# Interleaving the value projection, first attention scores and start of the attention output projection, with a new PSUM bank plan

A Trainium2 kernel in raw Bass, reviewed for correctness before it was run.

## The reference

~~~python
import jax, jax.numpy as jnp
from jax import lax
import numpy as np
D_MODEL = 1024
BATCH = 1
SEQ = 512
DEPTH = 2
CHUNK = 64
LEFT_CHUNKS = 8
BAND = LEFT_CHUNKS + 1
N_HEADS = 16
HEAD_DIM = D_MODEL // N_HEADS
D_ATT = N_HEADS * HEAD_DIM
REL_CLIP = 128
N_REL = 2 * REL_CLIP + 1
D_RNN = ((4 * D_MODEL // 3 + 127) // 128) * 128
RNN_BLOCKS = 16
RNN_BLOCK_DIM = D_RNN // RNN_BLOCKS
CONV_WIDTH = 4
LRU_C = 8.0
D_FF = ((8 * D_MODEL // 3 + 127) // 128) * 128
EPS = 1e-6
IN_SPLITS = (D_RNN, 2 * D_RNN, 2 * D_RNN + D_ATT, 2 * D_RNN + 2 * D_ATT,
             2 * D_RNN + 3 * D_ATT, 2 * D_RNN + 3 * D_ATT + D_MODEL)
D_IN = 2 * D_RNN + 3 * D_ATT + 2 * D_MODEL
kernel_name = "hybrid_rglru_chunkattn_macaron"
def rms_norm(x, g):
    xf = x.astype(jnp.float32)
    ms = jnp.mean(xf * xf, axis=-1, keepdims=True)
    return (xf * lax.rsqrt(ms + EPS) * g.astype(jnp.float32)).astype(x.dtype)
def swiglu(h, w_gate, w_up, w_down):
    return (jax.nn.silu(h @ w_gate) * (h @ w_up)) @ w_down
def causal_depthwise_conv(x, w, b):
    S = x.shape[1]
    xp = jnp.pad(x, ((0, 0), (CONV_WIDTH - 1, 0), (0, 0)))
    out = b
    for j in range(CONV_WIDTH):
        out = out + xp[:, j:j + S] * w[j]
    return out
def block_diag_linear(x, w, b):
    B, S, _ = x.shape
    xb = x.reshape(B, S, RNN_BLOCKS, RNN_BLOCK_DIM)
    return jnp.einsum('bshi,hij->bshj', xb, w).reshape(B, S, D_RNN) + b
def rg_lru(x, w_a, b_a, w_x, b_x, lam):
    r = jax.nn.sigmoid(block_diag_linear(x, w_a, b_a).astype(jnp.float32))
    i = jax.nn.sigmoid(block_diag_linear(x, w_x, b_x).astype(jnp.float32))
    log_a = -LRU_C * r * jax.nn.softplus(-lam.astype(jnp.float32))
    a = jnp.exp(log_a)
    inp = jnp.sqrt(-jnp.expm1(2.0 * log_a)) * (i * x.astype(jnp.float32))
    def combine(left, right):
        a_l, b_l = left
        a_r, b_r = right
        return a_l * a_r, a_r * b_l + b_r
    _, h = lax.associative_scan(combine, (a, inp), axis=1)
    return h.astype(x.dtype)
def rel_bias_index():
    q_pos = np.arange(CHUNK)[:, None]
    k_pos = np.arange(BAND * CHUNK)[None, :] - LEFT_CHUNKS * CHUNK
    return np.clip(q_pos - k_pos, -REL_CLIP, REL_CLIP) + REL_CLIP
def chunked_attention(q, k, v, rel_table):
    B, S, H, Dh = q.shape
    N = S // CHUNK
    qc = q.reshape(B, N, CHUNK, H, Dh)
    pad = ((0, 0), (LEFT_CHUNKS, 0), (0, 0), (0, 0), (0, 0))
    kp = jnp.pad(k.reshape(B, N, CHUNK, H, Dh), pad)
    vp = jnp.pad(v.reshape(B, N, CHUNK, H, Dh), pad)
    band_idx = np.arange(N)[:, None] + np.arange(BAND)[None, :]
    kb = kp[:, band_idx].reshape(B, N, BAND * CHUNK, H, Dh)
    vb = vp[:, band_idx].reshape(B, N, BAND * CHUNK, H, Dh)
    valid = np.repeat(band_idx >= LEFT_CHUNKS, CHUNK, axis=1)
    bias = rel_table.astype(jnp.float32)[:, rel_bias_index()]
    s = jnp.einsum('bnqhd,bnkhd->bhnqk', qc, kb).astype(jnp.float32) * (HEAD_DIM ** -0.5)
    s = s + bias[None, :, None]
    s = jnp.where(valid[None, None, :, None, :], s, -1e30)
    p = jax.nn.softmax(s, axis=-1).astype(v.dtype)
    o = jnp.einsum('bhnqk,bnkhd->bnqhd', p, vb)
    return o.reshape(B, S, H * Dh)
def setup_inputs(seed: int = 0) -> dict:
    key = jax.random.key(seed)
    ks = jax.random.split(key, 32)
    nrm = lambda k, shape, scale: jax.random.normal(k, shape, jnp.float32) * scale
    gain = lambda k, shape: 1.0 + 0.02 * jax.random.normal(k, shape, jnp.float32)
    u = jax.random.uniform(ks[9], (DEPTH, D_RNN), jnp.float32, minval=0.9, maxval=0.999)
    a0 = u ** (1.0 / LRU_C)
    return {
        "x": nrm(ks[0], (BATCH, SEQ, D_MODEL), 1.0),
        "norm_ffn1": gain(ks[1], (DEPTH, D_MODEL)),
        "ffn1_w_gate": nrm(ks[2], (DEPTH, D_MODEL, D_FF), D_MODEL ** -0.5),
        "ffn1_w_up": nrm(ks[3], (DEPTH, D_MODEL, D_FF), D_MODEL ** -0.5),
        "ffn1_w_down": nrm(ks[4], (DEPTH, D_FF, D_MODEL), D_FF ** -0.5),
        "norm_mix": gain(ks[5], (DEPTH, D_MODEL)),
        "w_in": nrm(ks[6], (DEPTH, D_MODEL, D_IN), D_MODEL ** -0.5),
        "gate_bias": nrm(ks[7], (DEPTH, 2 * D_MODEL), 0.01),
        "conv_w": nrm(ks[8], (DEPTH, CONV_WIDTH, D_RNN), CONV_WIDTH ** -0.5),
        "conv_b": nrm(ks[10], (DEPTH, D_RNN), 0.01),
        "rg_w_a": nrm(ks[11], (DEPTH, RNN_BLOCKS, RNN_BLOCK_DIM, RNN_BLOCK_DIM), RNN_BLOCK_DIM ** -0.5),
        "rg_b_a": nrm(ks[12], (DEPTH, D_RNN), 0.01),
        "rg_w_x": nrm(ks[13], (DEPTH, RNN_BLOCKS, RNN_BLOCK_DIM, RNN_BLOCK_DIM), RNN_BLOCK_DIM ** -0.5),
        "rg_b_x": nrm(ks[14], (DEPTH, D_RNN), 0.01),
        "rg_lambda": jnp.log(a0) - jnp.log1p(-a0),
        "w_up_a": nrm(ks[15], (DEPTH, D_RNN, D_MODEL), D_RNN ** -0.5),
        "q_gain": gain(ks[16], (DEPTH, HEAD_DIM)),
        "k_gain": gain(ks[17], (DEPTH, HEAD_DIM)),
        "rel_table": nrm(ks[18], (DEPTH, N_HEADS, N_REL), 0.1),
        "w_up_b": nrm(ks[19], (DEPTH, D_ATT, D_MODEL), D_ATT ** -0.5),
        "w_out": nrm(ks[20], (DEPTH, D_MODEL, D_MODEL), D_MODEL ** -0.5),
        "norm_ffn2": gain(ks[21], (DEPTH, D_MODEL)),
        "ffn2_w_gate": nrm(ks[22], (DEPTH, D_MODEL, D_FF), D_MODEL ** -0.5),
        "ffn2_w_up": nrm(ks[23], (DEPTH, D_MODEL, D_FF), D_MODEL ** -0.5),
        "ffn2_w_down": nrm(ks[24], (DEPTH, D_FF, D_MODEL), D_FF ** -0.5),
    }
def reference(x, norm_ffn1, ffn1_w_gate, ffn1_w_up, ffn1_w_down, norm_mix, w_in, gate_bias,
              conv_w, conv_b, rg_w_a, rg_b_a, rg_w_x, rg_b_x, rg_lambda, w_up_a,
              q_gain, k_gain, rel_table, w_up_b, w_out,
              norm_ffn2, ffn2_w_gate, ffn2_w_up, ffn2_w_down):
    B, S, _ = x.shape
    for l in range(DEPTH):
        x = x + 0.5 * swiglu(rms_norm(x, norm_ffn1[l]), ffn1_w_gate[l], ffn1_w_up[l], ffn1_w_down[l])
        h = rms_norm(x, norm_mix[l])
        proj = h @ w_in[l]
        xr, yr, q, k, v, g_a, g_b = jnp.split(proj, IN_SPLITS, axis=-1)
        hr = rg_lru(causal_depthwise_conv(xr, conv_w[l], conv_b[l]),
                    rg_w_a[l], rg_b_a[l], rg_w_x[l], rg_b_x[l], rg_lambda[l])
        y_a = (jax.nn.gelu(yr) * hr) @ w_up_a[l]
        qh = rms_norm(q.reshape(B, S, N_HEADS, HEAD_DIM), q_gain[l])
        kh = rms_norm(k.reshape(B, S, N_HEADS, HEAD_DIM), k_gain[l])
        vh = v.reshape(B, S, N_HEADS, HEAD_DIM)
        y_b = chunked_attention(qh, kh, vh, rel_table[l]) @ w_up_b[l]
        gates = jnp.concatenate([g_a, g_b], axis=-1) + gate_bias[l]
        gate_a = jax.nn.sigmoid(gates[..., :D_MODEL])
        gate_b = jax.nn.sigmoid(gates[..., D_MODEL:])
        x = x + (gate_a * y_a + gate_b * y_b) @ w_out[l]
        x = x + 0.5 * swiglu(rms_norm(x, norm_ffn2[l]), ffn2_w_gate[l], ffn2_w_up[l], ffn2_w_down[l])
    return x
_drawn_inputs = setup_inputs
def setup_inputs(seed=0):
    import zlib
    import numpy as np
    out = dict(_drawn_inputs(seed))
    spreads = {}
    factors = {'norm_ffn1': 4.392,
     'norm_mix': 5.79,
     'gate_bias': 8.0,
     'rg_b_a': 23.293,
     'rg_b_x': 8.0,
     'q_gain': 8.0,
     'k_gain': 8.0,
     'rel_table': 7.362,
     'norm_ffn2': 4.984,
     'conv_b': 3.129}
    for name, (base, spread) in spreads.items():
        noise = np.random.default_rng([zlib.crc32(name.encode()), seed]).standard_normal(out[name].shape)
        drawn = base * np.exp(spread * noise) if base else spread * noise
        out[name] = __import__('jax').numpy.asarray(drawn.astype(out[name].dtype))
    for name, factor in factors.items():
        out[name] = (out[name] * factor).astype(out[name].dtype)
    return out
~~~

## The kernel before

This version passed the check below.

Parts that the change does not touch are left out, as marked.

~~~python
from contextlib import ExitStack
import numpy as np
import concourse.bass as bass
from concourse import mybir
F32, F32R = mybir.dt.float32, mybir.dt.float32r
ACT, ALU = mybir.ActivationFunctionType, mybir.AluOpType
P = 128
D, S, DEPTH = 1024, 512, 2
HEADS, HD, CHUNK = 16, 64, 64
REL_CLIP, CONV, LRU_C, EPS = 128, 4, 8.0, 1e-6
RNN = ((4 * D // 3 + P - 1) // P) * P
RB = RNN // 16
FF = ((8 * D // 3 + P - 1) // P) * P
KD, KR, KF, KS = D // P, RNN // P, FF // P, S // P
PAIR = 2 * P
TURNS = FF // PAIR
SLOTS, AHEAD = 4, 3
CW = 4 * PAIR
XR0, YR0, Q0 = 0, RNN, 2 * RNN
K0, V0, G0 = Q0 + D, Q0 + 2 * D, Q0 + 3 * D
BANDS = [(m, g, k) for m in range(KR) for g in range(2) for k in (m - 1, m, m + 1) if 0 <= k < KR]
BPC = CW // P
RG_CHUNKS = -(-len(BANDS) // BPC)
# ... lines 24 to 27 left out
UP_A = [G11A, G11A, G11B, G11B]
XR_CHUNKS = (KR // 2) * len(G8) + 1
FFN_CHUNKS = TURNS * 4 + (KD // 2) * len(G22)
MIX_CHUNKS = 2 * XR_CHUNKS + RG_CHUNKS + sum(map(len, UP_A)) + 2 * KD + 2 * KD + KD + KD + KD
CHUNKS = 2 * FFN_CHUNKS + MIX_CHUNKS
BEFORE_ATTENTION = FFN_CHUNKS + MIX_CHUNKS - 2 * KD
PAR, NPAR = {}, 0
# ... lines 35 to 38 left out
RELW = 2 * REL_CLIP + 1
RELPAD = 3 * P - 1
RELROW = 5 * P
TURNED = [(4, 0, KS * P, (0,)), (5, KS * P, KS * P, (1, 3)), (7, 2 * KS * P, 2 * P, (2,))]
HALF_LN2 = 0.5 * float(np.log(2.0))
TINY = 1e-37
PER_TURN = {"hi_made": 4, "lo_made": 4, "chunk_begun": 4, "for_dve": 4, "silu_made": 2, "to_split": 2,
            "split_hi": 2, "split_lo": 2,
            **{f"bank_read{b}": 1 for b in range(4)}, **{f"raw_loaded{s}": 16 for s in range(SLOTS)}}
PER_LAYER = {
    "hi_made": CHUNKS, "lo_made": CHUNKS, "chunk_begun": CHUNKS, "for_act": 121, "for_dve": 211, "silu_made": 4 * TURNS,
    "square_made": 3 * KD + 2 * KD, "square_used": 3 * KD + 2 * KD, "rstd_made": 3,
    "to_split": 3 * KD + 4 * TURNS + KR + KD, "split_hi": 106, "split_lo": 98,
    "conv_begun": KR, "gated": KR, "tanh_made": KR, "logs_made": KR, "diff_made": KR, "drive_made": KR,
    "conv_step": 2 * KR, "scan_step": 2 * KR, "soft_step": 18, "lam_exp": 1, "decay_made": 1,
    "gelu_made": KR, "qk_made": 2 * KD, "qk_rstd": 2 * KD, "band_masked": 1, "q_placed": HEADS + 2,
    "exp_made": HEADS * KS, "prob_made": HEADS * KS, "inv_made": HEADS,
    "bank_read0": 47, "bank_read1": 46, "bank_read2": 56, "bank_read3": 56, "bank_read4": 40, "bank_read5": 38,
    "bank_read6": 30, "bank_read7": 38,
    **{f"raw_loaded{s}": 16 * CHUNKS // SLOTS for s in range(SLOTS)},
    "band_loaded0": 16 * HEADS, "band_loaded1": 16 * HEADS, "par_loaded": 16}
class Count:
    def __init__(self, start):
        self.n, self.loops = start, {}
    def value(self):
        v = self.n
        for reg, per in self.loops.values():
            v = reg * per + v
# ... lines 67 to 98 left out
def trunk(nc, x_in, w_gate1, w_up1, w_down1, w_in, rg_band, w_up_a, w_up_b, w_out, w_gate2, w_up2, w_down2,
          params, rel_rev, first_gain, out):
    rel_rows = nc.dram_tensor("rel_rows", (DEPTH * HEADS, RELROW), F32)
    rel_band = nc.dram_tensor("rel_band", (DEPTH * HEADS, P, S), F32)
    ctx = ExitStack()
    with ctx:
        def sb(name, shape, dt=F32):
            return ctx.enter_context(nc.sbuf_tensor(name, shape, dt))
        def sem(name):
            return ctx.enter_context(nc.semaphore(name))
# ... lines 109 to 123 left out
        def views(*parts):
            made = []
            with ExitStack() as scope:
                for n, (name, shape, dt) in enumerate(parts):
                    made.append(scope.enter_context(nc.sbuf_tensor(name, shape, dt)))
            return made
        R = KR * S
# ... lines 131 to 136 left out
        TRI = P * (KS * (KS + 1) // 2)
# ... lines 138 to 150 left out
        ps = ctx.enter_context(nc.psum_tensor("ps", [P, 8, S], F32))
# ... lines 152 to 166 left out
        counted = {
# ... lines 168 to 175 left out
            **{f"bank_read{b}": bank_read[b] for b in range(8)},
            **{f"raw_loaded{s}": raw_loaded[s] for s in range(SLOTS)},
            **{f"band_loaded{n}": band_loaded[n] for n in range(2)}}
        par_free, gain_loaded = sem("par_free"), sem("gain_loaded")
        x_loaded, rel_loaded, rel_padded, rel_stored, consts_made = (
            sem("x_loaded"), sem("rel_loaded"), sem("rel_padded"), sem("rel_stored"), sem("consts_made"))
        out_made, out_stored = sem("out_made"), sem("out_stored")
        STARTS = {"lo_made": SLOTS}
        def counts(**starts):
            return Counts(counted, {**STARTS, **starts})
        def mix_bank(n):
            return 2 + n % 6
        XR_T, RG_T, YR_T, G_T, UA_T, QK_T, V_T, UB_T, OUT_T = np.cumsum(
            [0, KR, 2 * KR, KR, 2 * KD, KD, 2 * KD, KD, KD]).tolist()
        block = ctx.enter_context(nc.Block())
        @block.sync
        def _(sp):
            C = counts(lo_made=0)
            place = [0]
            def load(src, shape):
                s = place[0] % SLOTS
                place[0] += 1
                sp.wait_ge(lo_made, C.next(lo_made))
                n = int(np.prod(shape))
                dst = raw[:, s, 0:n].rearrange("p (a b) -> p a b", a=shape[0]) if len(shape) == 2 else raw[:, s, 0:n]
                sp.dma_start(dst, src).then_inc(raw_loaded[s], 16)
            def rows(w, kt):
                return w.rearrange("l (k p) n -> p (l k) n", p=P)
            def pairs(w, kt, l, col, n_pairs, groups):
                v_ = rows(w, kt)
                for j in range(n_pairs):
# ... lines 207 to 220 left out
            with sp.Fori(0, DEPTH) as l:
                C.enter("layer", PER_LAYER, l)
                sp.wait_ge(par_free, l + 1)
                sp.dma_start(par[:, :].rearrange("p (a n) -> p a n", a=1),
                             params.rearrange("l p n -> p l n")[:, bass.ds(l, 1), :]).then_inc(par_loaded, 16)
                ffn(w_gate1, w_up1, w_down1, l)
                win = rows(w_in, KD)
                for base, band in ((XR0, False), (0, True), (YR0, False)):
                    if band:
                        bands = rg_band.rearrange("l p n -> p l n")
                        for c in range(RG_CHUNKS):
                            n = min(CW, len(BANDS) * P - c * CW)
                            load(bands[:, bass.ds(l, 1), c * CW:c * CW + n], (1, n))
                    else:
                        pairs(w_in, KD, l, base, KR // 2, G8)
                        load(win[:, bass.ds(l * KD, KD), base + (KR - 1) * P:base + KR * P], (KD, P))
                pairs(w_in, KD, l, G0, KD, G8)
                pairs(w_up_a, KR, l, 0, KD // 2, UP_A)
                pairs(w_in, KD, l, Q0, KD, G8)
                for half in range(2):
                    for a in range(0, KD, 2):
                        load(win[:, bass.ds(l * KD + a, 2), V0 + half * S:V0 + (half + 1) * S], (2, S))
                pairs(w_up_b, KD, l, 0, 2, G8)
                sp.wait_ge(band_masked, C.next(band_masked))
                sp.wait_ge(rel_stored, 32)
                for head in range(HEADS):
                    if head >= 2:
                        sp.wait_ge(exp_made, C.next(exp_made, KS))
                    band = rel_band[:, :, :].rearrange("h p n -> p h n")[:, bass.ds(l * HEADS + head, 1), :]
                    for p_, w_ in ((0, S - CHUNK), (CHUNK, S)):
                        sp.dma_start(tmp[p_:p_ + CHUNK, head % 2, 0:w_].rearrange("p (a n) -> p a n", a=1),
                                     band[p_:p_ + CHUNK, :, 0:w_]).then_inc(band_loaded[head % 2], 16)
                C.step(exp_made, 2 * KS)
                v_ = rows(w_up_b, KD)
                for j in range(2, KD // 2):
                    for a, b in G8:
                        load(v_[:, bass.ds(l * KD + a, b - a), j * PAIR:(j + 1) * PAIR], (b - a, PAIR))
                pairs(w_out, KD, l, 0, KD // 2, G8)
                ffn(w_gate2, w_up2, w_down2, l)
                C.leave("layer", DEPTH)
            for _ in range(AHEAD):
                load(rows(w_up_b, KD)[:, 0:4, 0:PAIR], (4, PAIR))
            sp.wait_ge(out_made, 2 * KS)
            sp.dma_start(out.rearrange("b (t p) d -> p (b t) d", p=P), y_tok[:, :, :]).then_inc(out_stored, 16)
            sp.wait_ge(out_stored, 16)
        @block.gpsimd
        def _(pool):
            C = counts()
            nc.gpsimd.memset(soft[:, 0, :], 0.0).then_inc(chunk_begun, AHEAD)
            nc.gpsimd.memset(soft[:, 1, :], 0.0).then_inc(square_used, 2)
            nc.gpsimd.memset(soft[:, 2, :], 0.0).then_inc(par_free, 1)
            nc.gpsimd.memset(ident[:, :], 0.0).then_inc(consts_made, 1)
            nc.gpsimd.memset(ones[:, :], 1.0).then_inc(lo_made, SLOTS)
            nc.gpsimd.memset(ones_head[:, :], 0.0).then_inc(consts_made, 1)
            pool.wait_ge(consts_made, 2)
            nc.gpsimd.affine_select(out=ident[:, :], in_=ident[:, :], compare_op=ALU.not_equal, fill=1.0, base=0,
                                    pattern=[[-1, P]], channel_multiplier=1).then_inc(consts_made, 1)
            nc.gpsimd.memset(ones_head[0:HD, 0:HD], 1.0).then_inc(consts_made, 1)
            pool.wait_ge(consts_made, 4)
            nc.gpsimd.memset(ones_head[HD:P, HD:P], 1.0).then_inc(consts_made, 1)
            pool.wait_ge(consts_made, 5)
            def lo(c, s):
                pool.wait_ge(hi_made, c + 1)
                nc.gpsimd.tensor_tensor(wlo[:, s, :], raw[:, s, :], whi[:, s, :].bitcast(F32),
                                        ALU.subtract).then_inc(lo_made, 1)
            for c in range(AHEAD):
                lo(c, c)
            with pool.Fori(0, DEPTH) as l:
                C.enter("layer", PER_LAYER, l)
                with pool.Fori(0, BEFORE_ATTENTION // SLOTS) as n:
                    for s in range(SLOTS):
                        lo(l * CHUNKS + n * SLOTS + (AHEAD + s), (AHEAD + s) % SLOTS)
                pool.wait_ge(qk_made, C.next(qk_made, 2 * KD))
                for head in range(HEADS):
                    if head >= 2:
                        pool.wait_ge(prob_made, C.next(prob_made, KS))
                    if head:
                        pool.wait_ge(q_placed, C.now(q_placed))
                    p_ = head % 2 * HD
                    zeros = ones_head[p_:p_ + HD, HD - p_:HD - p_ + 1].to_broadcast([HD, S])
                    nc.gpsimd.tensor_tensor(square[p_:p_ + HD, head % 2, :], q[p_:p_ + HD, head // 2, :], zeros,
                                            ALU.add).then_inc(q_placed, C.made(q_placed))
                    if head < 2:
                        nc.gpsimd.tensor_tensor(square[p_:p_ + HD, 1 - head % 2, :], zeros, zeros, ALU.add
                                                ).then_inc(q_placed, C.made(q_placed))
                C.step(prob_made, 2 * KS)
                with pool.Fori(0, (CHUNKS - BEFORE_ATTENTION) // SLOTS) as n:
# ... lines 308 to 311 left out
        def _(act):
            C = counts()
            place = [0]
            def ring(n=1):
                for _ in range(n):
                    s = place[0] % SLOTS
# ... lines 318 to 329 left out
            def squared(t, src):
                act.wait_ge(square_used, C.next(square_used))
                nc.scalar.activation(square[:, t % 2, :], src, ACT.Square).then_inc(square_made, C.made(square_made))
            def summed(ahead):
                C.step(square_used, ahead)
# ... lines 335 to 377 left out
            with act.Fori(0, DEPTH) as l:
# ... lines 379 to 397 left out
                def conv_hi(t):
                    act.wait_ge(bank_read[mix_bank(XR_T + t)], C.now(bank_read[mix_bank(XR_T + t)]))
                    nc.scalar.activation(u_hi[:, t, :], u[:, t, :], ACT.Copy).then_inc(split_hi, C.made(split_hi))
                for t in range(0, KR, 2):
# ... lines 402 to 412 left out
                for m in range(KR):
                    for g in range(2):
# ... lines 415 to 420 left out
                        read(mix_bank(RG_T + 2 * m + g), gate[:, m % 2, :] if g else r[:, m, :], ACT.Sigmoid,
                             bias=col("b_x" if g else "b_a", m))
                act.wait_ge(bank_read[mix_bank(RG_T + 2 * KR - 1)], C.now(bank_read[mix_bank(RG_T + 2 * KR - 1)]))
                act.wait_ge(decay_made, C.next(decay_made))
                for m in range(KR):
# ... lines 426 to 469 left out
                def head_rstd(t, ahead):
                    if t >= 2:
                        act.wait_ge(qk_made, C.next(qk_made))
                    summed(ahead)
                    nc.scalar.activation(gate[:, t % 2, :], ps[:, t % 2, :], ACT.Ln,
# ... lines 475 to 479 left out
                for t in range(0, 2 * KD, 2):
                    ring(2)
                    for n in (t, t + 1):
                        b = mix_bank(QK_T + n)
                        act.wait_ge(for_act, C.next(for_act))
                        squared(n, ps[:, b, :])
                        nc.scalar.activation(qk[n // KD][:, n % KD, :], ps[:, b, :], ACT.Copy
                            ).then_inc(bank_read[b], C.made(bank_read[b]))
                    if t:
                        head_rstd(t - 2, -1)
                        head_rstd(t - 1, 0)
                head_rstd(2 * KD - 2, 1)
                head_rstd(2 * KD - 1, 2)
                C.step(qk_made, 2)
                ring(8)
                for n in range(2 * KS):
                    C.step(bank_read[mix_bank(V_T + n)])
                def exps(head):
                    for i in range(KS):
                        C.step(bank_read[i])
                        act.wait_ge(bank_read[i], C.now(bank_read[i]))
                        part = prob[head % 2][:, tri(i):tri(i + 1)]
                        nc.scalar.activation(part, part, ACT.Exp, scale=-1.0,
                                                                  bias=mx[:, head % 2, i:i + 1],
                                                                  accum_out=total[:, head % 2, i:i + 1]
                                                                      ).then_inc(exp_made, C.made(exp_made))
                exps(0)
                exps(1)
                for head in range(HEADS):
                    for b, at, width, _ in TURNED:
                        act.wait_ge(for_act, C.next(for_act))
                        nc.scalar.activation(pt[:, at:at + width], ps[:, b, 0:width], ACT.Copy
                                             ).then_inc(bank_read[b], C.made(bank_read[b]))
                    if head + 2 < HEADS:
                        exps(head + 2)
                    if head % 2:
                        act.wait_ge(for_act, C.next(for_act))
                        nc.scalar.activation(h_hi[:, head // 2, :], ps[:, 6, :], ACT.Copy
                                             ).then_inc(split_hi, C.made(split_hi))
                        C.step(bank_read[6])
# ... lines 520 to 535 left out
        def _(dve):
            C = counts(square_used=2)
# ... lines 538 to 542 left out
            def added(t):
                dve.wait_ge(square_made, C.next(square_made, 2 if t == 1 else 1))
                if t > 1:
                    dve.wait_ge(square_used, C.now(square_used))
                nc.vector.tensor_tensor(square[:, t % 2, :], square[:, t % 2, :], square[:, (t + 1) % 2, :],
                                        ALU.add).then_inc(square_used, C.made(square_used))
            def squares_behind(t):
# ... lines 550 to 553 left out
                if t == KD - 1:
                    C.step(square_made)
                    C.step(square_used, 2)
            def renewed(t, gain, first=False):
                if t >= 2 or not first:
                    dve.wait_ge(split_lo, C.now(split_lo))
# ... lines 560 to 583 left out
            def ffn(to_ffn):
                with dve.Fori(0, TURNS) as i:
                    C.enter("turn", PER_TURN, i)
                    for m in range(2):
                        dve.wait_ge(for_dve, C.next(for_dve))
                        nc.vector.tensor_tensor(gate[:, m, :], ps[:, m, :], rstd, ALU.mult
                                                ).then_inc(bank_read[m], C.made(bank_read[m]))
                    for m in range(2):
                        dve.wait_ge(split_lo, C.now(split_lo, 1 - m))
                        dve.wait_ge(for_dve, C.next(for_dve))
                        nc.vector.tensor_tensor(tmp[:, m, :], ps[:, 2 + m, :], rstd, ALU.mult
                                                ).then_inc(bank_read[2 + m], C.made(bank_read[2 + m]))
# ... lines 596 to 605 left out
                for t in range(KD):
                    dve.wait_ge(for_dve, C.next(for_dve))
                    nc.vector.scalar_tensor_tensor(
                        x[:, t, :], ps[:, 4 + t % 4, :], 0.5, x[:, t, :], ALU.mult, ALU.add
# ... lines 610 to 620 left out
            for t in range(KD):
                dve.wait_ge(for_dve, C.next(for_dve))
                nc.vector.tensor_copy(x[:, t, :], ps[:, t, :]).then_inc(bank_read[t], C.made(bank_read[t]))
                dve.wait_ge(bank_read[t], C.now(bank_read[t]))
                renewed(t, next_gain[:, t:t + 1], True)
            with dve.Fori(0, DEPTH) as l:
# ... lines 627 to 664 left out
                def conv(t):
                    b = mix_bank(XR_T + t)
                    dve.wait_ge(conv_begun, C.next(conv_begun))
                    for back in range(1, CONV):
# ... lines 669 to 671 left out
                        if back < CONV - 1:
                            ins.then_inc(conv_step, C.made(conv_step))
                            dve.wait_ge(conv_step, C.now(conv_step))
                        else:
                            ins.then_inc(bank_read[b], C.made(bank_read[b]))
                for t in range(0, KR, 2):
                    both = range(t, min(t + 2, KR))
# ... lines 679 to 682 left out
                for m in range(KR):
                    C.step(bank_read[mix_bank(RG_T + 2 * m)])
                    C.step(bank_read[mix_bank(RG_T + 2 * m + 1)])
                    dve.wait_ge(bank_read[mix_bank(RG_T + 2 * m + 1)], C.now(bank_read[mix_bank(RG_T + 2 * m + 1)]))
                    nc.vector.tensor_tensor(u[:, m, :], u[:, m, :], gate[:, m % 2, :], ALU.mult
                        ).then_inc(gated, C.made(gated))
                def yr_out(t):
                    dve.wait_ge(for_dve, C.next(for_dve))
                    nc.vector.tensor_copy(y[:, t, :], ps[:, mix_bank(YR_T + t), :]
                                          ).then_inc(bank_read[mix_bank(YR_T + t)],
                                                     C.made(bank_read[mix_bank(YR_T + t)]))
                for m in range(KR + 3):
# ... lines 695 to 733 left out
                for t in range(2 * KD):
                    C.step(bank_read[mix_bank(G_T + t)])
                    if t == KD - 1:
                        dve.wait_ge(bank_read[mix_bank(G_T + t)], C.now(bank_read[mix_bank(G_T + t)]))
                for t in range(KD):
                    b = mix_bank(UA_T + t)
                    dve.wait_ge(for_dve, C.next(for_dve))
                    nc.vector.tensor_tensor(ya_out[:, t, :], ps[:, b, :], ya_out[:, t, :], ALU.mult
                                            ).then_inc(bank_read[b], C.made(bank_read[b]))
                C.step(square_made, 2 * KD)
                C.step(square_used, 2 * KD)
                def qk_scaled(t):
# ... lines 746 to 748 left out
                    nc.vector.scalar_tensor_tensor(
                        part, part, col("k_gain") if t >= KD else qg[:, :], gate[:, t % 2, :], ALU.mult, ALU.mult
                            ).then_inc(qk_made, C.made(qk_made))
                for t in range(2 * KD):
                    C.step(bank_read[mix_bank(QK_T + t)])
                    if t % 2 and t > 1:
                        qk_scaled(t - 3)
                        qk_scaled(t - 2)
                qk_scaled(2 * KD - 2)
                qk_scaled(2 * KD - 1)
                dve.wait_ge(qk_made, C.now(qk_made))
                for half in range(2):
                    for t in range(KS):
                        b = mix_bank(V_T + half * KS + t)
                        dve.wait_ge(for_dve, C.next(for_dve))
                        nc.vector.tensor_copy(v[t][:, half * S:(half + 1) * S], ps[:, b, :]
                            ).then_inc(bank_read[b], C.made(bank_read[b]))
                def biased(head):
                    dve.wait_ge(band_loaded[head % 2], C.next(band_loaded[head % 2], 32))
                    for i in range(KS):
                        dve.wait_ge(for_dve, C.next(for_dve))
                        nc.vector.memset(carrier[0:1, head * KS + i:head * KS + i + 1], 0.0)
                        nc.vector.tensor_tensor_reduce(
                            prob[head % 2][:, tri(i):tri(i + 1)], ps[:, i, 0:(i + 1) * P],
                            tmp[:, head % 2, S - (i + 1) * P:S], -1.0, 3e38, ALU.add, ALU.min,
                            mx[:, head % 2, i:i + 1]).then_inc(bank_read[i], C.made(bank_read[i]))
                def normalised(head):
                    e = head % 2
                    dve.wait_ge(exp_made, C.next(exp_made, KS))
                    nc.vector.reciprocal(inv[:, e, :], total[:, e, :]).then_inc(inv_made, C.made(inv_made))
                    dve.wait_ge(inv_made, C.now(inv_made))
                    for i in range(KS):
                        part = prob[e][:, tri(i):tri(i + 1)]
                        nc.vector.tensor_scalar(part, part, inv[:, e, i:i + 1], None, ALU.mult
                                                ).then_inc(prob_made, C.made(prob_made))
                biased(0)
                biased(1)
                normalised(0)
                for head in range(HEADS):
                    if head + 1 < HEADS:
                        normalised(head + 1)
                    if head + 2 < HEADS:
                        biased(head + 2)
                    for b, *_ in TURNED:
                        C.step(bank_read[b])
                    if head % 2:
                        t = head // 2
                        dve.wait_ge(split_hi, C.next(split_hi))
                        nc.vector.tensor_tensor(h_lo[:, t, :], ps[:, 6, :], h_hi[:, t, :].bitcast(F32), ALU.subtract
                                                ).then_inc(bank_read[6], C.made(bank_read[6]))
                def merged(t):
                    b = mix_bank(UB_T + t)
                    dve.wait_ge(for_dve, C.next(for_dve))
                    nc.vector.tensor_tensor(tmp[:, t % 2, :], ps[:, b, :], gb_out[:, t, :],
                                                             ALU.mult).then_inc(bank_read[b], C.made(bank_read[b]))
# ... lines 804 to 814 left out
                for t in range(KD):
                    b = mix_bank(OUT_T + t)
                    dve.wait_ge(for_dve, C.next(for_dve))
                    nc.vector.tensor_tensor(x[:, t, :], ps[:, b, :], x[:, t, :], ALU.add
                                            ).then_inc(bank_read[b], C.made(bank_read[b]))
# ... lines 820 to 827 left out
            for t in range(KS):
                dve.wait_ge(for_dve, C.next(for_dve))
                nc.vector.tensor_copy(y_tok[:, t, S:D], ps[:, 2 * t + 1, :]).then_inc(out_made, 1)
        @block.tensor
        def _(pe):
            C = counts()
            place = [0]
            begun = [True]
            def chunk():
                s = place[0] % SLOTS
                place[0] += 1
                pe.wait_ge(lo_made, C.next(lo_made))
                begun[0] = False
                return s
            def product(b, w_hi, w_lo, x_hi, x_lo, start, stop):
                ins = pe.matmul(ps[:, b, :], w_hi, x_lo, start=start, stop=False)
                if not begun[0]:
                    ins.then_inc(chunk_begun, C.made(chunk_begun))
                    begun[0] = True
                pe.matmul(ps[:, b, :], w_hi, x_hi, start=False, stop=False)
                return pe.matmul(ps[:, b, :], w_lo, x_hi, start=False, stop=stop)
            def columns(s, at, m):
                return whi[:, s, at + m * P:at + (m + 1) * P], wlo[:, s, at + m * P:at + (m + 1) * P]
            def pair(groups, kt, banks, hi, lo, ready, wait, behind=None):
                for g, (a, z) in enumerate(groups):
                    s = chunk()
                    for m, b in enumerate(banks):
# ... lines 855 to 861 left out
                        if g == len(groups) - 1:
                            ins.then_inc(ready, C.made(ready))
                            C.step(bank_read[b])
                    if behind:
                        behind(g)
            def single(b, hi, lo, ready):
                s = chunk()
                pe.wait_ge(bank_read[b], C.now(bank_read[b]))
                for kk in range(KD):
                    ins = product(b, *columns(s, kk * P, 0), hi[:, kk, :], lo[:, kk, :], kk == 0, kk == KD - 1)
                ins.then_inc(ready, C.made(ready))
                C.step(bank_read[b])
            def summed(b):
# ... lines 875 to 892 left out
            for t in range(KD):
                for n in range(KS):
                    ins = pe.transpose(ps[:, t, n * P:(n + 1) * P], x_tok[:, n, t * P:(t + 1) * P], ident[:, :])
                ins.then_inc(for_dve, C.made(for_dve))
                C.step(bank_read[t])
            with pe.Fori(0, DEPTH) as l:
# ... lines 899 to 905 left out
                for n, (m, g, kk) in enumerate(BANDS):
# ... lines 907 to 917 left out
                    if last:
                        ins.then_inc(for_act, C.made(for_act))
                        C.step(bank_read[b])
                for t in range(0, KR - 1, 2):
# ... lines 922 to 925 left out
                for t in range(0, KD, 2):
                    pair(UP_A[t // 2], KR, (mix_bank(UA_T + t), mix_bank(UA_T + t + 1)), ya_hi, ya_lo, for_dve,
                         t == 0)
                def head_sums(t):
                    for n in (t, t + 1):
                        pe.wait_ge(square_made, C.next(square_made))
                        pe.wait_ge(bank_read[n % 2], C.now(bank_read[n % 2]))
                        pe.matmul(ps[:, n % 2, :], ones_head[:, :], square[:, n % 2, :], start=True, stop=True
                                  ).then_inc(square_used, 1)
                        C.step(bank_read[n % 2])
                for t in range(0, 2 * KD, 2):
                    pair(G8, KD, (mix_bank(QK_T + t), mix_bank(QK_T + t + 1)), h_hi, h_lo, for_act, False)
                    if t:
                        head_sums(t - 2)
                head_sums(2 * KD - 2)
                for half in range(2):
                    for a in range(0, KD, 2):
                        s = chunk()
                        for t in range(KS):
                            b = mix_bank(V_T + half * KS + t)
                            if a == 0:
                                pe.wait_ge(bank_read[b], C.now(bank_read[b]))
                            for kk in (a, a + 1):
                                at = (kk - a) * S
                                tok = slice(t * P, (t + 1) * P)
                                w = whi[:, s, at:at + S]
                                ins = pe.matmul(ps[:, b, :], h_lo[:, kk, tok], w, start=kk == 0, stop=False)
                                if not begun[0]:
                                    ins.then_inc(chunk_begun, C.made(chunk_begun))
                                    begun[0] = True
                                pe.matmul(ps[:, b, :], h_hi[:, kk, tok], w, start=False, stop=False)
                                ins = pe.matmul(ps[:, b, :], h_hi[:, kk, tok], wlo[:, s, at:at + S], start=False,
                                                stop=kk == KD - 1)
                            if a == KD - 2:
                                ins.then_inc(for_dve, C.made(for_dve))
                                C.step(bank_read[b])
                for b in range(8):
                    pe.wait_ge(bank_read[b], C.now(bank_read[b]))
                pe.wait_ge(qk_made, C.next(qk_made, 2 * KD))
                def scores(head):
                    t = head // 2
                    if head != 1:
                        pe.wait_ge(q_placed, C.next(q_placed, 1 if head else 4))
                    for i in range(KS):
                        pe.wait_ge(bank_read[i], C.now(bank_read[i]))
                        pe.matmul(ps[:, i, 0:(i + 1) * P], square[:, head % 2, i * P:(i + 1) * P],
                                  k[:, t, 0:(i + 1) * P], start=True, stop=True
                                  ).then_inc(for_dve, C.made(for_dve))
                        C.step(bank_read[i])
                scores(0)
                scores(1)
                for head in range(HEADS):
                    p_ = (head % 2) * HD
                    pe.wait_ge(prob_made, C.next(prob_made, KS))
                    for b, _, _, keys in TURNED:
                        pe.wait_ge(bank_read[b], C.now(bank_read[b]))
                        at = 0
                        for j in keys:
                            for i in range(j, KS):
                                ins = pe.transpose(ps[:, b, at:at + P],
                                                   prob[head % 2][:, tri(i) + j * P:tri(i) + (j + 1) * P], ident[:, :])
                                at += P
                        ins.then_inc(for_act, C.made(for_act))
                        C.step(bank_read[b])
                    if head + 2 < HEADS:
                        scores(head + 2)
                    if head % 2 == 0:
                        pe.wait_ge(bank_read[6], C.now(bank_read[6]))
                    for b, at, _, keys in TURNED:
                        pe.wait_ge(bank_read[b], C.now(bank_read[b]))
                        for j in keys:
                            ins = pe.matmul(ps[p_:p_ + HD, 6, j * P:S], v[j][:, head * HD:(head + 1) * HD],
                                            pt[:, at:at + (KS - j) * P], start=j == 0, stop=j == TURNED[-1][3][-1])
                            at += (KS - j) * P
                    if head % 2:
                        ins.then_inc(for_act, C.made(for_act))
                        C.step(bank_read[6])
                pe.wait_ge(bank_read[6], C.now(bank_read[6]))
                for t in range(0, KD, 2):
                    pair(G8, KD, (mix_bank(UB_T + t), mix_bank(UB_T + t + 1)), h_hi, h_lo, for_dve, False)
                for t in range(0, KD, 2):
                    pair(G8, KD, (mix_bank(OUT_T + t), mix_bank(OUT_T + t + 1)), m_hi, m_lo, for_dve, t == 0)
                ffn()
                C.leave("layer", DEPTH)
            for b in range(1, 8):
                pe.wait_ge(bank_read[b], C.now(bank_read[b]))
            for t in range(KS):
                for half in range(2):
                    for n in range(KD // 2):
                        ins = pe.transpose(ps[:, 2 * t + half, n * P:(n + 1) * P],
                                           x[:, half * (KD // 2) + n, t * P:(t + 1) * P], ident[:, :])
                    ins.then_inc(for_dve if half else for_act, C.made(for_dve if half else for_act))
def tri(i):
    return P * (i * (i + 1) // 2)
def kernel(**inputs):
# ... lines 1021 to 1048 left out
    args = [nc.dram_tensor(n, v.shape, mybir.dt.from_np(v.dtype), kind="ExternalInput").ap()
            for n, v in arrays.items()]
    args.append(nc.dram_tensor("out", (1, S, D), F32, kind="ExternalOutput").ap())
# ... lines 1052 to 1054 left out
~~~

## The change

The change keeps the tensor engine busy around attention. The last head sums and the scores of heads 0 and 1 are issued between the weight chunks of the V projection, and the first half of the first pair of the `w_up_b` product is issued in the slots of heads 14 and 15 that have no scores left to compute. To make room, V takes the banks `[2, 3, 4, 5, 6, 7, 4, 5]`, the output projections are renumbered from bank 2, and the per-layer bank counts follow. The relative-bias loads, the activation-engine ring steps and the low-part conversions move so that each engine meets the new order.

~~~diff
--- before.py
+++ after.py
@@ -52,10 +52,10 @@
     "conv_begun": KR, "gated": KR, "tanh_made": KR, "logs_made": KR, "diff_made": KR, "drive_made": KR,
     "conv_step": 2 * KR, "scan_step": 2 * KR, "soft_step": 18, "lam_exp": 1, "decay_made": 1,
     "gelu_made": KR, "qk_made": 2 * KD, "qk_rstd": 2 * KD, "band_masked": 1, "q_placed": HEADS + 2,
     "exp_made": HEADS * KS, "prob_made": HEADS * KS, "inv_made": HEADS,
-    "bank_read0": 47, "bank_read1": 46, "bank_read2": 56, "bank_read3": 56, "bank_read4": 40, "bank_read5": 38,
-    "bank_read6": 30, "bank_read7": 38,
+    "bank_read0": 47, "bank_read1": 46, "bank_read2": 56, "bank_read3": 56,
+    "bank_read4": 41, "bank_read5": 39, "bank_read6": 29, "bank_read7": 37,
     **{f"raw_loaded{s}": 16 * CHUNKS // SLOTS for s in range(SLOTS)},
     "band_loaded0": 16 * HEADS, "band_loaded1": 16 * HEADS, "par_loaded": 16}
 class Count:
     def __init__(self, start):
@@ -184,10 +184,11 @@
         def counts(**starts):
             return Counts(counted, {**STARTS, **starts})
         def mix_bank(n):
             return 2 + n % 6
-        XR_T, RG_T, YR_T, G_T, UA_T, QK_T, V_T, UB_T, OUT_T = np.cumsum(
-            [0, KR, 2 * KR, KR, 2 * KD, KD, 2 * KD, KD, KD]).tolist()
+        XR_T, RG_T, YR_T, G_T, UA_T, QK_T = np.cumsum([0, KR, 2 * KR, KR, 2 * KD, KD]).tolist()
+        V_BANKS = [2, 3, 4, 5, 6, 7, 4, 5]
+        UB_T, OUT_T = 0, KD
         block = ctx.enter_context(nc.Block())
         @block.sync
         def _(sp):
             C = counts(lo_made=0)
@@ -236,21 +237,25 @@
                         load(win[:, bass.ds(l * KD, KD), base + (KR - 1) * P:base + KR * P], (KD, P))
                 pairs(w_in, KD, l, G0, KD, G8)
                 pairs(w_up_a, KR, l, 0, KD // 2, UP_A)
                 pairs(w_in, KD, l, Q0, KD, G8)
-                for half in range(2):
-                    for a in range(0, KD, 2):
-                        load(win[:, bass.ds(l * KD + a, 2), V0 + half * S:V0 + (half + 1) * S], (2, S))
-                pairs(w_up_b, KD, l, 0, 2, G8)
                 sp.wait_ge(band_masked, C.next(band_masked))
                 sp.wait_ge(rel_stored, 32)
-                for head in range(HEADS):
+                def band_of(head):
                     if head >= 2:
                         sp.wait_ge(exp_made, C.next(exp_made, KS))
                     band = rel_band[:, :, :].rearrange("h p n -> p h n")[:, bass.ds(l * HEADS + head, 1), :]
                     for p_, w_ in ((0, S - CHUNK), (CHUNK, S)):
                         sp.dma_start(tmp[p_:p_ + CHUNK, head % 2, 0:w_].rearrange("p (a n) -> p a n", a=1),
                                      band[p_:p_ + CHUNK, :, 0:w_]).then_inc(band_loaded[head % 2], 16)
+                band_of(0)
+                band_of(1)
+                for half in range(2):
+                    for a in range(0, KD, 2):
+                        load(win[:, bass.ds(l * KD + a, 2), V0 + half * S:V0 + (half + 1) * S], (2, S))
+                pairs(w_up_b, KD, l, 0, 2, G8)
+                for head in range(2, HEADS):
+                    band_of(head)
                 C.step(exp_made, 2 * KS)
                 v_ = rows(w_up_b, KD)
                 for j in range(2, KD // 2):
                     for a, b in G8:
@@ -286,13 +291,17 @@
             for c in range(AHEAD):
                 lo(c, c)
             with pool.Fori(0, DEPTH) as l:
                 C.enter("layer", PER_LAYER, l)
-                with pool.Fori(0, BEFORE_ATTENTION // SLOTS) as n:
+                with pool.Fori(0, BEFORE_ATTENTION // SLOTS - 1) as n:
                     for s in range(SLOTS):
                         lo(l * CHUNKS + n * SLOTS + (AHEAD + s), (AHEAD + s) % SLOTS)
                 pool.wait_ge(qk_made, C.next(qk_made, 2 * KD))
                 for head in range(HEADS):
+                    if head == 2:
+                        pool.wait_ge(q_placed, C.now(q_placed))
+                        for s in range(SLOTS):
+                            lo(l * CHUNKS + (BEFORE_ATTENTION - SLOTS + AHEAD + s), (AHEAD + s) % SLOTS)
                     if head >= 2:
                         pool.wait_ge(prob_made, C.next(prob_made, KS))
                     if head:
                         pool.wait_ge(q_placed, C.now(q_placed))
@@ -487,14 +496,14 @@
                             ).then_inc(bank_read[b], C.made(bank_read[b]))
                     if t:
                         head_rstd(t - 2, -1)
                         head_rstd(t - 1, 0)
+                ring()
                 head_rstd(2 * KD - 2, 1)
                 head_rstd(2 * KD - 1, 2)
                 C.step(qk_made, 2)
-                ring(8)
-                for n in range(2 * KS):
-                    C.step(bank_read[mix_bank(V_T + n)])
+                for b in V_BANKS:
+                    C.step(bank_read[b])
                 def exps(head):
                     for i in range(KS):
                         C.step(bank_read[i])
                         act.wait_ge(bank_read[i], C.now(bank_read[i]))
@@ -502,9 +511,11 @@
                         nc.scalar.activation(part, part, ACT.Exp, scale=-1.0,
                                                                   bias=mx[:, head % 2, i:i + 1],
                                                                   accum_out=total[:, head % 2, i:i + 1]
                                                                       ).then_inc(exp_made, C.made(exp_made))
+                ring(6)
                 exps(0)
+                ring()
                 exps(1)
                 for head in range(HEADS):
                     for b, at, width, _ in TURNED:
                         act.wait_ge(for_act, C.next(for_act))
@@ -755,15 +766,8 @@
                         qk_scaled(t - 3)
                         qk_scaled(t - 2)
                 qk_scaled(2 * KD - 2)
                 qk_scaled(2 * KD - 1)
-                dve.wait_ge(qk_made, C.now(qk_made))
-                for half in range(2):
-                    for t in range(KS):
-                        b = mix_bank(V_T + half * KS + t)
-                        dve.wait_ge(for_dve, C.next(for_dve))
-                        nc.vector.tensor_copy(v[t][:, half * S:(half + 1) * S], ps[:, b, :]
-                            ).then_inc(bank_read[b], C.made(bank_read[b]))
                 def biased(head):
                     dve.wait_ge(band_loaded[head % 2], C.next(band_loaded[head % 2], 32))
                     for i in range(KS):
                         dve.wait_ge(for_dve, C.next(for_dve))
@@ -780,11 +784,20 @@
                     for i in range(KS):
                         part = prob[e][:, tri(i):tri(i + 1)]
                         nc.vector.tensor_scalar(part, part, inv[:, e, i:i + 1], None, ALU.mult
                                                 ).then_inc(prob_made, C.made(prob_made))
+                def v_out(half):
+                    for t in range(KS):
+                        b = V_BANKS[half * KS + t]
+                        dve.wait_ge(for_dve, C.next(for_dve))
+                        nc.vector.tensor_copy(v[t][:, half * S:(half + 1) * S], ps[:, b, :]
+                                              ).then_inc(bank_read[b], C.made(bank_read[b]))
+                dve.wait_ge(qk_made, C.now(qk_made))
+                v_out(0)
                 biased(0)
                 biased(1)
                 normalised(0)
+                v_out(1)
                 for head in range(HEADS):
                     if head + 1 < HEADS:
                         normalised(head + 1)
                     if head + 2 < HEADS:
@@ -936,14 +949,23 @@
                 for t in range(0, 2 * KD, 2):
                     pair(G8, KD, (mix_bank(QK_T + t), mix_bank(QK_T + t + 1)), h_hi, h_lo, for_act, False)
                     if t:
                         head_sums(t - 2)
-                head_sums(2 * KD - 2)
+                def scores(head):
+                    t = head // 2
+                    if head != 1:
+                        pe.wait_ge(q_placed, C.next(q_placed, 1 if head else 4))
+                    for i in range(KS):
+                        pe.wait_ge(bank_read[i], C.now(bank_read[i]))
+                        pe.matmul(ps[:, i, 0:(i + 1) * P], square[:, head % 2, i * P:(i + 1) * P],
+                                  k[:, t, 0:(i + 1) * P], start=True, stop=True
+                                  ).then_inc(for_dve, C.made(for_dve))
+                        C.step(bank_read[i])
                 for half in range(2):
                     for a in range(0, KD, 2):
                         s = chunk()
                         for t in range(KS):
-                            b = mix_bank(V_T + half * KS + t)
+                            b = V_BANKS[half * KS + t]
                             if a == 0:
                                 pe.wait_ge(bank_read[b], C.now(bank_read[b]))
                             for kk in (a, a + 1):
                                 at = (kk - a) * S
@@ -958,23 +980,22 @@
                                                 stop=kk == KD - 1)
                             if a == KD - 2:
                                 ins.then_inc(for_dve, C.made(for_dve))
                                 C.step(bank_read[b])
-                for b in range(8):
+                        if (half, a) == (0, 0):
+                            head_sums(2 * KD - 2)
+                        if (half, a) == (1, 2):
+                            pe.wait_ge(qk_made, C.next(qk_made, 2 * KD))
+                            scores(0)
+                        if (half, a) == (1, 4):
+                            scores(1)
+                for b in range(4, 8):
                     pe.wait_ge(bank_read[b], C.now(bank_read[b]))
-                pe.wait_ge(qk_made, C.next(qk_made, 2 * KD))
-                def scores(head):
-                    t = head // 2
-                    if head != 1:
-                        pe.wait_ge(q_placed, C.next(q_placed, 1 if head else 4))
-                    for i in range(KS):
-                        pe.wait_ge(bank_read[i], C.now(bank_read[i]))
-                        pe.matmul(ps[:, i, 0:(i + 1) * P], square[:, head % 2, i * P:(i + 1) * P],
-                                  k[:, t, 0:(i + 1) * P], start=True, stop=True
-                                  ).then_inc(for_dve, C.made(for_dve))
-                        C.step(bank_read[i])
-                scores(0)
-                scores(1)
+                def up_b_begun(m):
+                    b = mix_bank(UB_T + m)
+                    pe.wait_ge(bank_read[b], C.now(bank_read[b]))
+                    for kk in range(*G8[0]):
+                        product(b, *columns(ub_slot, kk * PAIR, m), h_hi[:, kk, :], h_lo[:, kk, :], kk == 0, False)
                 for head in range(HEADS):
                     p_ = (head % 2) * HD
                     pe.wait_ge(prob_made, C.next(prob_made, KS))
                     for b, _, _, keys in TURNED:
@@ -986,12 +1007,17 @@
                                                    prob[head % 2][:, tri(i) + j * P:tri(i) + (j + 1) * P], ident[:, :])
                                 at += P
                         ins.then_inc(for_act, C.made(for_act))
                         C.step(bank_read[b])
+                    if head % 2 == 0:
+                        pe.wait_ge(bank_read[6], C.now(bank_read[6]))
                     if head + 2 < HEADS:
                         scores(head + 2)
-                    if head % 2 == 0:
-                        pe.wait_ge(bank_read[6], C.now(bank_read[6]))
+                    elif head + 2 == HEADS:
+                        ub_slot = chunk()
+                        up_b_begun(0)
+                    else:
+                        up_b_begun(1)
                     for b, at, _, keys in TURNED:
                         pe.wait_ge(bank_read[b], C.now(bank_read[b]))
                         for j in keys:
                             ins = pe.matmul(ps[p_:p_ + HD, 6, j * P:S], v[j][:, head * HD:(head + 1) * HD],
@@ -1000,9 +1026,17 @@
                     if head % 2:
                         ins.then_inc(for_act, C.made(for_act))
                         C.step(bank_read[6])
                 pe.wait_ge(bank_read[6], C.now(bank_read[6]))
-                for t in range(0, KD, 2):
+                s = chunk()
+                for m in range(2):
+                    b = mix_bank(UB_T + m)
+                    for kk in range(*G8[1]):
+                        ins = product(b, *columns(s, (kk - G8[1][0]) * PAIR, m), h_hi[:, kk, :], h_lo[:, kk, :],
+                                      False, kk == KD - 1)
+                    ins.then_inc(for_dve, C.made(for_dve))
+                    C.step(bank_read[b])
+                for t in range(2, KD, 2):
                     pair(G8, KD, (mix_bank(UB_T + t), mix_bank(UB_T + t + 1)), h_hi, h_lo, for_dve, False)
                 for t in range(0, KD, 2):
                     pair(G8, KD, (mix_bank(OUT_T + t), mix_bank(OUT_T + t + 1)), m_hi, m_lo, for_dve, t == 0)
                 ffn()
~~~

## The check

The check is the build for the chip, then a run in the instruction-level simulator with its race detector on. The run must end, and the outputs must be finite and agree with the reference within bounds. The ways it can end:

A. it passes
B. a data race: two accesses to the same memory (SBUF, PSUM or DRAM) that nothing orders, a PSUM bank conflict among them
C. a semaphore race: a wait that different increments can meet, or an increment or clear that is not ordered with a wait and can change what the wait sees
D. deadlock or hang: instructions wait on each other for ever, whether the build finds the cycle, the simulator stops, or the run times out
E. NaN or inf turns up in an output or on the way
F. wrong values: finite, but they differ from the reference by more than the check allows
G. a read of memory that was never written or still holds another tile's data, or an access out of bounds
H. the build refuses the kernel: no space, an operand or instruction that the hardware rules do not allow, or a check of the builder such as low-precision accumulation
I. the chip stops the program with an error

## The review, before the run

Sizes used: KD=8, KR=11, KS=4. With two groups in `G8`, the visible counts and divisibility by four put layer-relative chunks at Q/K 128–143, V 144–151 and up-B 152–159, with `BEFORE_ATTENTION` = 152. Group lists in omitted lines are inferred.

**Bank totals.** V plus up-B plus out used each of banks 2–7 four times before. Now V gives 1,1,2,2,1,1; up-B (2,3,4,5,6,7,2,3) and out (4,5,6,7,2,3,4,5) together give 3,3,3,3,2,2. The sums are 4,4,5,5,3,3, which is +1 on banks 4 and 5 and −1 on banks 6 and 7. The edited `PER_LAYER` entries (41, 39, 29, 37) say the same.

**`for_dve` order.** PE increments for V half 0, scores(0), scores(1), V half 1. DVE consumes `v_out(0)`, `biased(0)`, `biased(1)`, `normalised(0)`, `v_out(1)`. These match four by four.

**Weight ring.** ACT's Q/K loop ends at hi(146). `ring()` makes 147, `ring(6)` makes 148–153, and the last `ring()` makes 154, so the total is still eight. hi(c) needs chunk c−3 begun.
- hi(147) needs chunk 144, which PE begins before `head_sums(2 * KD - 2)`. The final `head_rstd` pair therefore cannot starve.
- hi(153) needs chunk 150, which follows scores(0). scores(0) needs `q_placed` 4. Pool places q after lo(150), which needs hi(150) and so chunk 147. There is no cycle.
- Pool's shortened loop covers lo 3–150, and head 2 covers 151–154 in slots 3,0,1,2. The tail loop resumes at 155. PE needs lo(151) only after scores(1), when heads 0 and 1 are already placed.
- hi(154) needs chunk 151 and follows exps(0), which needs only scores(0).

**SP order.** `load` of 155 waits for lo(151), and `band_of(2)` waits for exps(0). Both are reachable. The earlier `band_masked` wait cannot block on V: Pool's code and the Q/K loops leave no room for that increment, so it comes from ACT or DVE before the Q projection.

**Bank reuse.**
- V half 1 reuses banks 4 and 5 behind `pe.wait_ge(bank_read[b], C.now(bank_read[b]))`, met by `v_out(0)`.
- scores(0) waits separately on banks 0–3, which covers the ACT reads of the head sums and the half-0 copies. Narrowing the later wait to `range(4, 8)` loses nothing.
- The open V groups in 4–7 share no bank with the scores in 0–3.

**`square`.** Pool overwrites it only after all 16 `qk_made`, which follow the last head sums through ACT and DVE.

**Early up-B.** Banks 2 and 3 are last read by `biased(15)`, and PE waits on them. The bank 6 wait now precedes `up_b_begun(0)`. At head 14 it covers DVE's writes through `h_lo[:, 6, :]`, and those follow `split_hi`; the early half reads only kk 0–3. Heads 14 and 15 use banks 4, 5, 7 and 6, so the open groups in 2 and 3 survive. `start` is set only at kk=0 and `stop` only at kk=7. The second half uses `kk - G8[1][0]`, matching the chunk layout. hi(156), which reuses slot 0, waits for chunk 153, after both uses of `ub_slot`.

**Moved bank 6 wait.** At even head h+1, PE waits for DVE's subtraction for head h before issuing scores(h+3). DVE needs only scores(h+2) by then, so this costs a stall at most.

**V before use.** PV waits on banks 4–7 for half 1. Half 0's banks 2 and 3 were waited on in scores(0).

**Aliasing.** `prob` is now written while V still reads `h_hi`/`h_lo`, but those are filled during attention while `prob` is live, so they cannot share memory. RNN operands that might overlap were consumed by earlier PE work.

**Numerics.** The products and their order within each accumulation are unchanged.

**Least trusted place:** the early `band_of(0)` and `band_of(1)` writes into `tmp`, which now rest on `band_masked` alone. The masked region in `tmp` must survive until `biased`, and no visible code uses `tmp` in between, so the semaphore should mark the buffer free. Omitted uses of `tmp` or of fixed banks are the remaining risk.

A 0.90, B 0.04, C 0.01, D 0.025, E 0.003, F 0.012, G 0.004, H 0.005, I 0.001

Forecast: A

## The result

The version passed the check.

## An earlier try

An earlier version of this change failed with a data race:

~~~text
RaceCondition: Serialization hazard (Pool instruction with Q7 core 0 reading SBUF partitions 64-79 then Pool instruction with Q7 core 4 reading SBUF partitions 64-79): the earlier instruction is Pool instruction #169 and engine Pool is only synchronized with Pool instructions through #167 when the current instruction issues; two Q7 cores both reading, or both writing, the same 16 SBUF partitions at the same time can corrupt data and hang the Pool engine (seen on trn2 hardware). Make the Pool engine wait for the earlier instruction's completion before it issues the current one.
Earlier instruction:
I-1586 :  PL TensorTensor out=[dt.float32@square_set+65536:[[1024, 64], [1, 512]]] in=[dt.float32@ones_head_set+8192:[[128, 64], [0, 512]], dt.float32@ones_head_set+8192:[[128, 64], [0, 512]]] op=AluOpType.add  update:S[q_placed]++1
Current instruction:
I-1592 :  PL TensorTensor wait:S[hi_made]>=R[Pool_tmp_1589] out=[dt.float32r@wlo_set+3072:[[4096, 128], [1, 1024]]] in=[dt.float32@raw_set+3072:[[4096, 128], [1, 1024]], dt.float32@whi_set+3072:[[4096, 128], [1, 1024]]] op=AluOpType.subtract  update:S[lo_made]++1
~~~

From that version to this one:

~~~diff
--- before.py
+++ after.py
@@ -292,18 +292,19 @@
                 lo(c, c)
             with pool.Fori(0, DEPTH) as l:
                 C.enter("layer", PER_LAYER, l)
                 with pool.Fori(0, BEFORE_ATTENTION // SLOTS - 1) as n:
                     for s in range(SLOTS):
                         lo(l * CHUNKS + n * SLOTS + (AHEAD + s), (AHEAD + s) % SLOTS)
                 pool.wait_ge(qk_made, C.next(qk_made, 2 * KD))
                 for head in range(HEADS):
                     if head == 2:
+                        pool.wait_ge(q_placed, C.now(q_placed))
                         for s in range(SLOTS):
                             lo(l * CHUNKS + (BEFORE_ATTENTION - SLOTS + AHEAD + s), (AHEAD + s) % SLOTS)
                     if head >= 2:
                         pool.wait_ge(prob_made, C.next(prob_made, KS))
                     if head:
                         pool.wait_ge(q_placed, C.now(q_placed))
                     p_ = head % 2 * HD
                     zeros = ones_head[p_:p_ + HD, HD - p_:HD - p_ + 1].to_broadcast([HD, S])
                     nc.gpsimd.tensor_tensor(square[p_:p_ + HD, head % 2, :], q[p_:p_ + HD, head // 2, :], zeros,
~~~

## Which parts matter

Each of these was run through the same check:

- the change without its part at lines 962 to 1004 (from `for b in range(8):`) of the kernel before: was refused by the build ("AssertionError: ('layer', 'square_made', 38, 40) /   line 1074, in kernel: trunk(nc, *args) /   line 844, in trunk: @block.tensor")

## Why

**Pool, before the late low parts.** At head 1 Pool zeroes `square[64:128, 0]`. The first conversion after that is `lo` of chunk `BEFORE_ATTENTION - SLOTS + AHEAD`, which is `BEFORE_ATTENTION - 1`, the last V chunk, in slot 3. The earlier try failed on exactly this pair. Its earlier instruction writes `square_set+65536`, which is partition 64 with rows of 1024, and its current one writes `wlo_set+3072`, which is slot 3.

The tool says Q7 core 0 and core 4 both read partitions 64-79. The Trainium skill, "GPSIMD Engine Reference", states that consecutive Pool instructions are not a barrier between cores.

The wait inside `lo` is on `hi_made`. By the review's inferred ring rule, the high part of chunk 151 needs of PE only that chunk 148 has begun, and PE begins that before scores(0). It therefore implies nothing about `q_placed`. The one added line, `pool.wait_ge(q_placed, C.now(q_placed))` under `if head == 2:`, orders the pair. The version with it passes.

**Pool's split loop.** Heads 0 and 1 must be placed before the last two of the four late conversions. If the loop had kept its full trip count, Pool would wait in `lo` for the high part of chunk 153. By the same inferred rule that needs chunk 150 begun, which PE begins after scores(0), and PE issues those only after `q_placed` reaches 4. Pool's placements stand later in its own code, so the wait would close on itself (not run).

**PSUM banks.** scores(0) and scores(1) run while V half 1 is open. `V_BANKS` puts that half in 6, 7, 4, 5, and scores use 0–3. Under the old numbering `V_T` was 84, so half 1 sat in 6, 7, 2, 3. A score matmul with `start=True` in bank 2 or 3 would then have hit an open sum. The Trainium skill, "PSUM — Partial Sum Buffer", says such a start clears the other group's bits without an error. Likewise the old `UB_T` of 92 would open the first up-B pair in 4 and 5, which `TURNED` uses in every head. With `UB_T` = 0 it opens in 2 and 3. Neither slip was run.

**Early up-B operands.** `up_b_begun` covers only `range(*G8[0])`, read as kk 0–3. The bank 6 wait at head 14 covers `h_lo` through tile 6, and the head 12 wait already covered tile 5. The second half follows the final bank 6 wait, which covers tile 7.

**Counts.** Banks 4 and 5 gain one read per layer, and 6 and 7 lose one, as in the edited `PER_LAYER`. The run without the tensor-engine part shows that such totals are checked when the kernel is built: it stopped on `('layer', 'square_made', 38, 40)`. Another hunk removes `head_sums(2 * KD - 2)` from its old place and this part restores it, so two waits were missing. That run never reached the simulator, so it says nothing of ordering.

**DVE order.** `for_dve` is one counter. PE increments for V half 0, scores(0), scores(1), V half 1, and DVE consumes `v_out(0)`, `biased(0)`, `biased(1)`, `v_out(1)`. `normalised(0)` takes none. Moving `v_out(1)` before `biased(1)` would leave the totals right and release DVE on the wrong bank (not run).

**Not settled.** No run isolates the early `band_of(0)` and `band_of(1)`, the moved bank 6 wait or the ring order. The pass speaks for the whole, not for any one of them. Other uses of `tmp` may lie in omitted lines, and the ring function lies partly in them.

## On a chip

No chip run is shown. By the tool message, two Q7 cores reading the same partitions at the same time can corrupt data and hang the Pool engine on trn2, so carrying the pass over to a chip relies on the race detector having modelled every such pair. Timing and agreement of values on hardware rest on nothing shown.

## The review in hindsight

The forecast of A was right. The steps that decided it were the chunk-by-chunk check of ring and q placement ("scores(0) needs `q_placed` 4. Pool places q after lo(150)") and the bank separation ("The open V groups in 4–7 share no bank with the scores in 0–3").

There is one real gap. The review followed Pool's new conversions at head 2 only for deadlock and never asked what orders them against Pool's own placements at head 1. It does not mention the `q_placed` wait under `if head == 2:`, whose absence made the earlier try race. Comparing the partition ranges, 64–127 against 0–127, and noting that `hi_made` for chunk 151 does not depend on `q_placed`, would have singled this line out. That core 0 serves partitions 64-79 of the earlier instruction is known from the tool message.

The review gave its least trust to the `tmp` loads instead. That was reasonable with lines left out, but the earlier try places the known danger on Pool.

## What to carry to other kernels

When work is moved between instructions of one GpSimd stream, compare the partition ranges of each instruction with those of the earlier ones not yet known to be complete. If they start at different partitions, look for a wait on the earlier one's completion, because program order does not order the Q7 cores. A build-time check of totals can find a lost wait or step that advances a count, as the `square_made` refusal shows, but the earlier try had reached the race detector with its totals accepted. When accumulation groups are interleaved, list the banks open at each point, since a start matmul clears a whole bank's bits in the quadrants it writes.
